# A change to a kernel

A Trainium2 kernel in Tile. Each change is traced through the code before it is run; then its result is given, and at the end why.

## The inputs

From the reference program:

~~~python
D_MODEL = 1024
BATCH = 1
SEQ = 256
DEPTH = 2
N_MIXERS = 2
N_POOL_GROUPS = 4
POOL_GROUP = D_MODEL // N_POOL_GROUPS
POOL_WINDOWS = (2, 4, 8, 16)
N_HEADS = 16
QK_NOPE = 64
QK_ROPE = 32
V_HEAD = 64
Q_LORA = D_MODEL // 4
KV_LORA = D_MODEL // 8
ROPE_THETA = 10000.0
D_FF = 11 * D_MODEL // 4
Q_BLOCK = 128
EPS = 1e-6
N_MOD = 9
N_POOL_LAYERS = (DEPTH + 1) // 2
N_MLA_LAYERS = DEPTH // 2
ATTN_SCALE = (QK_NOPE + QK_ROPE) ** -0.5
DEPTH_2 = 1
N_HEADS_A = 8
N_KV_HEADS_A = 2
HEAD_DIM_A = 64
IDX_HEADS = 8
IDX_DIM = 64
TOPK_MAX = 256
CONV_CH = 512
CONV_WIDTH = 31
N_MEM = 256
MEM_HEADS = 4
MEM_HEAD_DIM = 128
N_BRANCHES = 3
N_GROUPS = 4
EXPERTS_PER_GROUP = 8
N_EXPERTS = N_GROUPS * EXPERTS_PER_GROUP
TOP_K_INNER = 2
D_FF_EXPERT = 256
IN_COLS = sum(SPLIT_SIZES)
_drawn_inputs = setup_inputs
def setup_inputs(seed=0):
    out = dict(first_inputs(seed))
    for name, value in second_inputs(seed + 1).items():
        if name != "x":
            out[name + "_2"] = value
    return out
def setup_inputs(seed=0):
    import zlib
    import numpy as np
    out = dict(_drawn_inputs(seed))
    spreads = {}
    factors = {'pool_b': 2.883,
     'mla_q_norm': 4.269,
     'g_mix_2': 3.305,
     'b_gate_2': 8.0,
     'g_qa_2': 8.0,
     'g_ka_2': 8.0,
     'g_idx_k_2': 5.437,
     'conv_b_2': 8.0,
     'ln_g_2': 15.05,
     'ln_b_2': 37.712,
     'g_mem_2': 8.0,
     'g_qm_2': 8.0,
     'g_km_2': 8.0,
     'b_rg_2': 64.0,
     'b_re_2': 58.167,
     'g_ffn_2': 7.681}
    for name, (base, spread) in spreads.items():
        noise = np.random.default_rng([zlib.crc32(name.encode()), seed]).standard_normal(out[name].shape)
        drawn = base * np.exp(spread * noise) if base else spread * noise
        out[name] = __import__('jax').numpy.asarray(drawn.astype(out[name].dtype))
    for name, factor in factors.items():
        out[name] = (out[name] * factor).astype(out[name].dtype)
    return out
~~~

## The kernel

This version passes the check below. Parts that the changes do not touch are left out, as marked.

~~~python
from contextlib import ExitStack, contextmanager
import numpy as np
import concourse.bacc as bacc
import concourse.bass as bass
import concourse.tile as tile
from concourse import mybir
from concourse.bass_utils import run_bass_kernel_spmd
F32 = mybir.dt.float32
F32R = mybir.dt.float32r
AF = mybir.ActivationFunctionType
OP = mybir.AluOpType
AX = mybir.AxisListType
PSUM = bass.MemoryType.PSUM
S = 256
D = 1024
KT = D // 128
# ... lines 17 to 24 left out
GATE = 6
FILL = 4, 5, 6
WHOLE = 18
LINEAR = (0, 1), (2, 3), (4,), (5,), (6,), (7,), ()
SHARE = 2
SINGLE = 1000
# ... lines 31 to 33 left out
SCORES = 3, 5
ORDERS = "q q f s q d p q s d b", "q q f q d a q a d b"
WARM = 2, 2, 4, 2, 8
MAN = {mybir.EngineType.PE, mybir.EngineType.SP}
UNIT = 1024
BLK = 3 * UNIT
def late_units(l, s):
    out = [(c, l, s, j) for j in range(4) for c in "gu"] + [("o", l, s, 0)]
    for j in range(4, NJ):
        out += [("o", l, s, j - 3), ("g", l, s, j), ("u", l, s, j)]
    return out + [("o", l, s, NJ - i) for i in (3, 2, 1)]
# ... lines 45 to 51 stand in the diff
    return [units[i:i + 3] for i in range(0, len(units), 3)]
def spread(main, extra, first, last):
    out, k = list(main[:first]), 0
    for i in range(first, len(main)):
        want = min(len(extra), (i - first + 1) * len(extra) // (last - first))
        out += extra[k:want] + [main[i]]
        k = want
    return out
def mla_units():
    u = [("li", q) for q in range(4)] + [("ur", 0), ("un", 0), ("un", 1), ("uk", 0), ("uk", 1)]
    return u + [("uv", 0), ("uv", 1)] + [("mo", k) for k in range(8)]
def memory_units():
    return [("mem", 0), ("mem", 1)] + [("mk", q) for q in range(4)] + [("mv", q) for q in range(4)]
def mix_units():
    u = [("kv", q) for q in range(3)] + [(n, q) for n in ("qi", "qm", "qa") for q in range(4)]
    u += [("cv", i) for i in (0, 4, 1, 5, 2, 6, 3, 7)]
    u += [("br", 2, k) for k in range(4)] + [("gt", 16 + k) for k in range(8)]
    u += [("gt", k) for k in range(8)] + [("br", 0, k) for k in range(4)]
    u += [("gt", 8 + k) for k in range(8)] + [("br", 1, k) for k in range(4)]
    return u + [("wo", k) for k in range(8)]
def moe_blocks():
    out = [[("rt", 0)]]
    for e in range(N_EXP):
        out.append([("eu", e, q) for q in range(3)])
        out.append([("eu", e, 3)] + ([("ed", e - 2, 0), ("ed", e - 2, 1)] if e > 1 else []))
    return out + [[("ed", N_EXP - i, 0), ("ed", N_EXP - i, 1)] for i in (2, 1)]
def first_steps():
    return [(w[0], int(w[1:] or 0)) for w in FIRST.split()]
def first_unit(step, k):
    return {"s": [("ada", 0, KT + k)], "h": [("ada", 0, k)], "p": [("adp", 0, k)]}.get(step, [])
def plan():
    main, u = late_units(0, 0), []
    for step, k in first_steps():
        u += main[2 * k:2 * k + 2] if step == "c" else first_unit(step, k)
    u += spread(main[8:], ada_units(0, 16, 64), *SPREAD)
    u += [("pw", 0), ("pw", 1), ("pm", 0), ("pm", 1)]
# ... lines 88 to 93 left out
def packed(w, per):
# ... lines 95 to 97 left out
    for q in range(0, k, per):
# ... lines 99 to 101 left out
        out.append(u)
# ... lines 103 to 105 left out
def pool_window():
# ... lines 107 to 109 left out
    for g, w in enumerate(WINDOWS):
        lo, hi = np.clip(t - w // 2, 0, S), np.clip(t + w // 2, 0, S)
        cnt[g] = hi - lo
        m[:, g] = (t[:, None] >= lo) & (t[:, None] < hi)
# ... lines 114 to 116 left out
def unit_array(u, a):
# ... lines 118 to 126 left out
    if k == "adp":
# ... lines 128 to 133 left out
    if k == "pw":
        w = a["pool_w"][0][2 * u[1]:2 * u[1] + 2]
        return w.reshape(2, 2, 128, 256).transpose(2, 0, 1, 3).reshape(128, UNIT)
    if k == "pm":
# ... lines 138 to 140 left out
    if k in ("ur", "un"):
        w = a["mla_w_uq"][0]
        if k == "ur":
# ... lines 144 to 157 left out
    if k in ("kv", "qi", "qa", "qm", "cv", "gt"):
# ... lines 159 to 167 left out
        o = (1352 if k == "cv" else 2888) + u[1] * 128
# ... lines 169 to 176 left out
    if k == "rt":
# ... lines 178 to 197 left out
def col_array(a):
    out = []
    for name, w in COLS:
        out.append(np.reshape(a[name], (w, 128)).T)
    i = [n for n, _ in COLS].index("conv_w_2")
# ... lines 203 to 245 left out
class Feed:
    def __init__(self, b, stream, blocks, raw_bufs, unit_bufs):
        self.b, self.nc, self.stream, self.blocks = b, b.nc, stream, blocks
        self.R, self.U = raw_bufs, unit_bufs
        self.raw = [b.keep.tile([128, BLK], F32, name=f"raw{i}") for i in range(self.R)]
        self.hi, self.lo = (list(a) for a in zip(*(self.places(s) for s in range(self.U))))
# ... lines 252 to 258 left out
        for _ in range(min(self.R, len(blocks))):
            self.load()
    def load(self):
        i = self.loaded
        if i < len(self.blocks):
            n = len(self.blocks[i]) * UNIT
            step = UNIT if i < SINGLE else n
# ... lines 266 to 272 left out
    def src(self, k):
        i, q, _ = self.units[k]
        assert i < self.loaded
        return self.raw[i % self.R][:, q * UNIT:(q + 1) * UNIT]
    def can(self):
# ... lines 278 to 280 left out
        i, _, u = self.units[k]
# ... lines 282 to 310 left out
        for _ in range(n):
# ... lines 312 to 335 left out
    def more(self, pool, n):
        for s in range(self.U, self.U + n):
            for c, a in (("hi", self.hi), ("lo", self.lo)):
                a.append(pool.tile([128, UNIT], F32R, name=f"w{c}{s}"))
# ... lines 340 to 343 left out
    def whole(self, u):
        k = self.until(u)
        return self.src(k), lambda: self.finish(k)
    def as_float(self, u):
        s = self.slot_of[self.place[u]]
        a = [self.b.keep.tile([128, UNIT], F32, name=f"wf{c}", tag=f"w{c}{s}") for c in ("hi", "lo")]
        self.hi[s] = self.lo[s] = None
        return a
    def release(self, u):
        s = self.slot_of[self.place[u]]
        if self.hi[s] is None:
            self.hi[s], self.lo[s] = self.places(s)
        self.open.append(s)
    def places(self, s):
        return [self.b.keep.tile([128, UNIT], F32R, name=f"w{c}{s}", tag=f"w{c}{s}") for c in ("hi", "lo")]
    def held(self, u):
        s = self.slot_of[self.place[u]]
        return self.hi[s], self.lo[s]
COMMON = ("sqa", "sq", "sqh", "z", "ry", "gc", "shc", "scc", "rc", "rce")
class Build:
    def __init__(self, tc, ins, keep, psum):
        self.tc, self.nc, self.ins, self.keep = tc, tc.nc, ins, keep
        banks = [psum.tile([128, 512], F32, name=f"bank{i}") for i in range(8)]
        self.F, self.Y = banks[:4], banks[4:]
# ... lines 368 to 379 left out
        self.gate = []
# ... lines 381 to 391 left out
    def silu_c(self):
# ... lines 393 to 395 left out
        for k in range(KT):
            nc.tensor.matmul(self.Y[2 + k // 4][:, (k % 4) * 128:(k % 4 + 1) * 128], c[:, k:k + 1].to_broadcast([128, 128]),
                             self.const("ident"), start=k % 4 == 0, stop=True, skip_group_check=True)
        return lambda: [nc.scalar.copy(self.sc[:, i * 512:(i + 1) * 512], self.Y[2 + i]) for i in range(2)]
# ... lines 400 to 407 left out
    def streams(self, pool):
        self.stream = lambda name, dtype: pool.tile([128, KT, 258], dtype, name=name, tag=name)
        self.hh, self.hl = self.stream("hh", F32R), self.stream("hl", F32R)
        self.r = pool.tile([128, S], F32, name="r")
        for h in (self.hh, self.hl):
# ... lines 413 to 425 left out
    def behind(self):
        with ExitStack() as st:
            for i in self.gate:
# ... lines 429 to 436 left out
    def t(self, name, shape, dtype=F32, bufs=2, tag=None):
        if name in self.rings:
            self.rings[name].append(self.rings[name].pop(0))
            return self.rings[name][-1]
        pool = self.base if name in COMMON else self.tmp
        kw = {} if tag is None else {"tag": tag}
        return pool.tile([128] + list(shape), dtype, name=name, bufs=bufs, **kw)
    def ada_unit(self, u, raw):
        _, l, t = u
        self.nc.vector.scalar_tensor_tensor(raw, raw, 1.0, self.sc, op0=OP.mult, op1=OP.mult,
                                            accum_out=self.mod[l][:, t:t + 1])
    def mods(self, l, s, which, k=0, n=KT):
        o = s * 24 + which * 8 + k
        self.feed.until(("ada", l, o + n - 1))
        return self.mod[l][:, o:o + n], self.col("ada_b", l * 72 + o, n)
    def pre_cols(self, l, s, k=0, n=KT, into=None):
        nc = self.nc
        sh, sca = into or (self.t("shc", [KT]), self.t("scc", [KT]))
        a, b = sh[:, k:k + n], sca[:, k:k + n]
        m, bb = self.mods(l, s, 1, k, n)
        nc.vector.tensor_add(b, m, bb)
        nc.vector.scalar_tensor_tensor(b, b, 1.0, self.col("norm_g", (l * 6 + 2 * s) * 8 + k, n),
                                       op0=OP.add, op1=OP.mult)
        m, bb = self.mods(l, s, 0, k, n)
        nc.vector.tensor_add(a, m, bb)
        return sh, sca
    def post_cols(self, l, s, weight):
# ... lines 464 to 467 left out
        nc.vector.tensor_scalar(g, g, 1.0, weight, op0=OP.add, op1=OP.mult)
        nc.vector.tensor_mul(g, g, self.col("norm_g", (l * 6 + 2 * s + 1) * 8, 8))
        return g
    def rsqrt(self, v, n, name="rq"):
        nc = self.nc
        e, r = self.t(name + "e", [n]), self.t(name, [n])
        self.summed = nc.vector.tensor_scalar(e, v, EPS, None, op0=OP.add)
        nc.gpsimd.tensor_tensor(r, e, self.const("mhalf")[:, :n], op=OP.pow)
        return r
    def rstd_cols(self, parts, bank, const):
        nc, o = self.nc, self.const(const)
        for i, p in enumerate(parts):
            for b in range(2):
                nc.tensor.matmul(bank[:, b * 128:(b + 1) * 128], p[:, b * 128:(b + 1) * 128], o,
                                 start=b == 0 and i == 0, stop=i == len(parts) - 1, skip_group_check=True)
        return self.rsqrt(bank[:, 0:256:128], 2, "rc")
    def spread_cols(self, rc, bank, out=None):
        nc = self.nc
        for t in range(2):
            nc.tensor.matmul(bank[:, t * 128:(t + 1) * 128], rc[:, t:t + 1].to_broadcast([128, 128]),
                             self.const("ident"), start=t == 0, stop=True, skip_group_check=True)
        if out is not None:
# ... lines 490 to 508 left out
    def mm3(self, out, w, x, start, stop):
        nc = self.nc
        for i, (a, b) in enumerate(((w[0], x[0]), (w[1], x[0]), (w[0], x[1]))):
            nc.tensor.matmul(out, a, b, start=start and i == 0, stop=stop and i == 2,
                             skip_group_check=True)
    def split(self, hi, lo, src):
        self.nc.scalar.copy(hi, src)
        return self.nc.vector.tensor_sub(lo, src, hi.bitcast(F32))
    def split_scaled(self, hi, lo, src, scale):
        a = self.nc.scalar.activation(hi, src, AF.Copy, scale=scale)
        return a, self.nc.vector.scalar_tensor_tensor(lo, src, scale, hi.bitcast(F32), op0=OP.mult, op1=OP.subtract)
    def pair(self, name, shape, src, bufs=2):
        hi, lo = self.t(name + "h", shape, F32R, bufs), self.t(name + "l", shape, F32R, bufs)
        self.split(hi, lo, src)
        return hi, lo
    def h_at(self, k, c=slice(0, S)):
# ... lines 525 to 533 stand in the diff
        with self.tc.issue_after(after.ins):
            self.nc.scalar.activation(self.t("func", [1]), self.col("norm_g"), func)
# ... lines 536 to 542 stand in the diff
        both = self.tc.manual_schedule(engines={mybir.EngineType.DVE, mybir.EngineType.Activation})
        if rc is None:
# ... lines 545 to 574 stand in the diff
            self.gate = []
        fill[1]()
    def ffn(self, l, s, pre=None):
        nc, f, F, Y = self.nc, self.feed, self.F, self.Y
        w, act = {}, {}
        def bank(j):
            return F[j % 4]
        def pairs(j):
            return (F[2 * j:2 * j + 2] if j < 2 else Y[2 * (j % 2):2 * (j % 2) + 2])
        def take(j):
            for c in "gu":
                w[c, j] = f.take((c, l, s, j))
        def part(j, i, k):
            c = slice(k * 128, (k + 1) * 128)
            wt = w["gu"[i], j]
            if pre:
                out, x, start = pairs(j)[i][:, :258], self.h_at(k, slice(0, 258)), k == 0
            else:
                out, x, start = bank(j)[:, i * S:(i + 1) * S], self.h_at(k), k == 0 and i == 0
            self.mm3(out, (wt[0][:, c], wt[1][:, c]), x, start, k == KT - 1)
        def evac(j):
            sg, av = self.t("sg", [S]), self.t("av", [S])
            if pre:
                sw, gu = self.t("sw", [2]), self.t("gu", [2, S])
                for i in range(2):
                    ps = pairs(j)[i]
                    nc.scalar.copy(sw[:, i:i + 1], ps[:, S:S + 1])
                    nc.vector.tensor_mul(gu[:, i], ps[:, :S], self.r)
                nc.scalar.activation(sg, gu[:, 0], AF.Silu, bias=sw[:, 0:1])
                nc.vector.scalar_tensor_tensor(av, gu[:, 1], sw[:, 1:2], sg, op0=OP.add, op1=OP.mult)
# ... lines 605 to 607 left out
            act[j] = self.pair("a", [S], av, 3)
        def gemm2(j):
            wt = f.take(("o", l, s, j))
            a = act.pop(j)
            for d in range(KT):
                c = slice(d * 128, (d + 1) * 128)
                self.mm3(self.yt(d), (wt[0][:, c], wt[1][:, c]), a, j == 0 and d % 2 == 0, j == NJ - 1)
            f.free()
        if pre:
            for j in range(2):
                take(j)
            for k in range(KT):
                for j in range(2):
                    for i in range(2):
                        part(j, i, k)
# ... lines 623 to 625 left out
            rc = self.rstd_cols(parts, Y[2], "o1024")
            for i in range(2):
                for k in range(KT):
                    part(2, i, k)
                if i == 0:
                    self.spread_cols(rc, Y[3], self.r)
            f.free(2)
            take(3)
            for i in range(2):
                for k in range(KT):
                    part(3, i, k)
            f.free(2)
            self.gate = [self.summed]
            self.Y, self.F = F, Y
        else:
            self.first_chunks(take, part)
# ... lines 642 to 644 left out
        for j in range(4, NJ):
# ... lines 646 to 648 left out
            for k in range(KT):
                for i in range(2):
                    part(j, i, k)
# ... lines 652 to 658 left out
    def shift_column(self, k):
        w, done = self.feed.whole(("adp", 0, k))
        out = self.Y[2][:, k:k + 1]
        for i in range(KT):
            self.nc.tensor.matmul(out, w[:, i * 128:(i + 1) * 128], self.cc[:, i:i + 1], start=i == 0, stop=i == KT - 1,
                                  skip_group_check=True)
        done()
        return out
    def first_chunks(self, take, part):
        nc, f = self.nc, self.feed
        xr, one = self.t("xr", [KT, S], bufs=1), self.t("one", [KT], bufs=1)
        z = {}
        def modulated(k, sh, sca):
            z[k] = self.t("z", [S], bufs=2)
            for out in (self.h_at(k)[0], z[k]):
                nc.scalar.activation(out, xr[:, k], AF.Identity, bias=sh, scale=sca)
        def products(k, js):
            for j in js:
                for i in range(2):
                    part(j, i, k)
        with self.tc.manual_schedule(engines={mybir.EngineType.DVE, mybir.EngineType.Activation}):
            nc.vector.tensor_scalar(one, self.col("ada_b", KT, KT), 1.0, None, op0=OP.add)
# ... lines 681 to 684 left out
            for step, k in first_steps():
                if step == "q":
                    rc = self.rstd_cols(parts, self.Y[0], "o1024")
                elif step == "r":
                    self.spread_cols(rc, self.Y[1], self.r)
                elif step == "c":
                    take(k)
                elif step == "p":
                    shift = self.shift_column(k)
                else:
                    f.until(first_unit(step, k)[0])
                    shift = self.mod[0][:, k:k + 1]
                if waiting is not None:
                    hi, lo = self.h_at(waiting)
                    nc.vector.tensor_sub(lo, z.pop(waiting), hi.bitcast(F32))
                    products(waiting, chunks)
                    ready.append(waiting)
                    waiting = None
                if step == "c":
                    for q in ready:
                        products(q, [k])
                    chunks.append(k)
                if step in "hp":
                    sh, sca = self.t("sh0", [1]), self.t("sc0", [1])
                    nc.vector.tensor_mul(xr[:, k], self.x[:, k], self.r)
                    nc.vector.tensor_scalar(sca, self.mods(0, 0, 1, k, 1)[0], one[:, k:k + 1], self.col("norm_g", k),
                                            op0=OP.add, op1=OP.mult)
                    nc.vector.tensor_add(sh, shift, self.col("ada_b", k))
                    modulated(k, sh, sca)
                    waiting = k
            hi, lo = self.h_at(waiting)
            nc.vector.tensor_sub(lo, z.pop(waiting), hi.bitcast(F32))
            products(waiting, chunks)
        f.free(8)
    def yt(self, d):
        return self.Y[d // 2][:, (d % 2) * S:(d % 2 + 1) * S]
    def y2(self, q):
        return self.Y[q].rearrange("p (a b) -> p a b", a=2)
# ... lines 723 to 734 stand in the diff
        tok = [slice(0, 128), slice(128, 256)]
        G = (F[2], F[3]), (Y[0], Y[1])
        sw = self.t("psw", [2, 512], bufs=1)
        for q in range(2):
            nc.scalar.copy(sw[:, q], F[q])
        rcount = self.t("rcount", [4, S], bufs=1)
        nc.scalar.dma_start(rcount, self.ins["rcount"])
        bs = self.t("pbs", [KT], bufs=1)
        nc.vector.tensor_mul(bs, self.col("pool_b", 0, 8), self.col("pool_scale", 0, 8))
# ... lines 744 to 764 stand in the diff
        def mean(g):
            for d in range(2):
                for b in range(2):
                    c = slice(b * 128, (b + 1) * 128)
                    nc.tensor.matmul(total[:, c], sq[g][:, d, c], self.const("o1024"), start=g == 0 and d == 0 and b == 0,
                                     stop=g == 3 and d == 1, skip_group_check=True)
        for g in range(4):
# ... lines 772 to 782 stand in the diff
                last = nc.vector.scalar_tensor_tensor(y[:, k], ps[:, d * S:(d + 1) * S], self.col("pool_scale", k),
                                                      rcount[:, g], op0=OP.mult, op1=OP.mult)
                nc.scalar.activation(sq[g][:, d], y[:, k], AF.Square, bias=bs[:, k:k + 1])
        self.gate = [last]
# ... lines 787 to 795 stand in the diff
        nc = self.nc
        if isinstance(table, str):
            tab = self.const(table).rearrange("p (c t h) -> p c t h", c=2, t=2)
            table = [[tab[:, c, t] for c in range(2)]] * 2
        wide = lambda a: a[:, None, :].to_broadcast([128, heads, half])
        x = src[:, :, :half], src[:, :, half:]
        for c, op in ((0, OP.subtract), (1, OP.add)):
            a, b = (self.t(n, [256], bufs=self.rope_bufs, tag=n)[:, :heads * half].rearrange("p (h d) -> p h d", h=heads)
                    for n in ("ra", "rb"))
            nc.vector.tensor_mul(a, x[c], wide(table[c][0]))
            nc.vector.tensor_mul(b, x[1 - c], wide(table[1 - c][1]))
            nc.vector.tensor_tensor(out[:, :, c * half:(c + 1) * half], a, b, op=op)
    def softmax(self, src, cols):
# ... lines 809 to 813 left out
        for b in range(2):
            nc.scalar.activation(p[:, b], src[:, b], AF.Exp, bias=nb[:, b:b + 1], scale=cols[:, b:b + 1],
                                 accum_out=sm[:, b:b + 1])
        nc.vector.reciprocal(rs, sm)
        for b in range(2):
            if b < self.share:
                nc.scalar.activation(p[:, b], p[:, b], AF.Copy, scale=rs[:, b:b + 1])
# ... lines 821 to 823 left out
    def by_key(self, p, bank):
        pt = bank.rearrange("p (a b) -> p a b", a=2)
        for kt in range(2):
            for b in range(2):
                self.transposed(pt[:, kt, b * 128:(b + 1) * 128], p[:, b, kt * 128:(kt + 1) * 128])
        out = self.t("pt", [2, S], bufs=self.pt_bufs)
        self.nc.scalar.copy(out, pt)
# ... lines 831 to 834 left out
    def mla_shift(self):
        def piece(n):
            for q in (2 * n, 2 * n + 1):
                w = self.feed.take(("li", q), True)
                for k in (2 * q, 2 * q + 1):
                    c = slice((k % 2) * 416, (k % 2 + 1) * 416)
                    self.mm3(self.F[0][:, :416], self.shift_at(k), (w[0][:, c], w[1][:, c]), k == 0, k == KT - 1)
        return lambda: piece(0), lambda: piece(1)
    def mla(self):
        nc, f, F, Y = self.nc, self.feed, self.F, self.Y
        tok = [slice(0, 128), slice(128, 256)]
        parts = self.squares(self.xs, 2)
        for k in range(KT):
            w = f.held(("li", k // 2))
            rhs = tuple(p[:, (k % 2) * 416:(k % 2 + 1) * 416] for p in w)
            for out, x in ((F[1], self.h_at(k, tok[0])), (F[2], self.h_at(k, tok[1]))):
                self.mm3(out[:, :416], x, rhs, k == 0, k == KT - 1)
            if k % 2:
                f.release(("li", k // 2))
            if k == 2:
                f.until(("uk", 1))
            if k == KT - 2:
                rc = self.rstd_cols(parts, F[3], "o1024")
                self.gate = [self.summed]
                f.until(("uv", 0))
        two = lambda name, shape: tuple(self.t(name + c, shape, F32R, 1) for c in "hl")
# ... lines 861 to 864 left out
        nc.scalar.copy(sw, F[0][:, :416])
        self.table(AF.Exp, self.squared)
        for c in (slice(0, 256), slice(256, 416)):
            for t in range(2):
                nc.vector.scalar_tensor_tensor(lat[:, t, c], F[1 + t][:, c], rc[:, t:t + 1], sw[:, c],
                                               op0=OP.mult, op1=OP.add)
# ... lines 871 to 873 left out
        for c in range(2):
            nc.scalar.activation(cqT[:, c], Y[0][:, c * S:(c + 1) * S], AF.Copy, scale=self.col("mla_q_norm", c))
        ss = self.t("lss", [2, 2], bufs=1)
        jk = self.t("ljk", [S], bufs=1)
        for i, (c, n) in enumerate(((slice(256, 384), 128), (slice(0, 256), 256))):
            for t in range(2):
                nc.scalar.activation(jk[:, :n], lat[:, t, c], AF.Square, scale=float(n) ** -0.5,
                                     accum_out=ss[:, i, t:t + 1])
        rr = self.rsqrt(ss.rearrange("p a b -> p (a b)"), 4)
        nc.vector.tensor_scalar(rq, rr[:, 2:4], ATT_SCALE, None, op0=OP.mult)
        w, done = f.whole(("ur", 0))
        for t in range(2):
            for k in range(2):
                nc.tensor.matmul(Y[2 + t], cqT[:, k, tok[t]], w[:, k * 512:(k + 1) * 512], start=k == 0, stop=k == 1)
# ... lines 888 to 894 left out
        for t in range(2):
# ... lines 896 to 898 left out
            twice = kr[:, t][:, None].to_broadcast([128, 2, 32])
            self.split(k2[:, t, :, 0], k2[:, t, :, 1], twice)
        for t in range(2):
            self.transposed(Y[1][:, tok[t]], kv[:, t])
        self.split(*kvT, Y[1][:, :S])
# ... lines 904 to 908 left out
        nc.scalar.copy(krT, Y[1][:, S:])
# ... lines 910 to 918 left out
        for h in range(19):
# ... lines 920 to 928 left out
            if h < 16:
                self.gate = [st.scores(h)]
# ... lines 931 to 947 left out
    def attend_stages(self, kv, cqT, kvT, krT, qr, rq):
        b, nc, f = self, self.nc, self.feed
        F, Y = self.F, self.Y
        tok = [slice(0, 128), slice(128, 256)]
        un = [f.whole(("un", k)) for k in range(2)]
# ... lines 953 to 955 left out
        of = lambda w, h: tuple(a[:, (h % 8) * 128:(h % 8 + 1) * 128] for a in w[h // 8])
        class Stages:
            def qn(self, m, bank=QN):
                c = slice(m * 128, (m + 1) * 128)
                for k in range(2):
                    nc.tensor.matmul(bank[:, :S], un[k][0][:, c], cqT[:, k], start=k == 0, stop=k == 1)
# ... lines 962 to 986 left out
            def scores(self, h):
                ps, q = S2[h % 2], ql[h // 2]
                for t in range(2):
                    out = ps[:, t * S:(t + 1) * S]
                    b.mm3(out, (q[0][:, h % 2, tok[t]], q[1][:, h % 2, tok[t]]), kvT, t == 0, False)
                    nc.tensor.matmul(out, qt[h // 2][:, h % 2, tok[t]], krT, start=False, stop=True,
                                     skip_group_check=True)
# ... lines 994 to 1027 left out
    def whole_tile(self, ps, unit, x, start=True):
        w, done = self.feed.whole(unit)
        for k in range(KT):
            self.nc.tensor.matmul(ps, w[:, k * 128:(k + 1) * 128], x[k], start=start and k == 0, stop=k == KT - 1,
                                  skip_group_check=True)
# ... lines 1033 to 1039 left out
    def mem_unit(self, k, src):
        nc, u = self.nc, self.feed.units[k][2]
        s = self.feed.slot_of[k]
        hi, lo = self.feed.hi[s], self.feed.lo[s]
# ... lines 1044 to 1047 left out
        for i in (0, 2):
            first = u[1] == 0 and i == 0
# ... lines 1050 to 1053 left out
    def mem_products(self, name, banks):
# ... lines 1055 to 1057 left out
        def part(q):
# ... lines 1059 to 1091 left out
    def turn_tiles(self, dst, src, banks, scale=None):
        for q in range(2):
# ... lines 1094 to 1100 left out
            else:
                _, last = self.split_scaled(*parts, banks[q], scale)
        return last
    def mixer(self, rc, rcm):
        nc, f, F, Y = self.nc, self.feed, self.F, self.Y
        tok = [slice(0, 128), slice(128, 256)]
# ... lines 1107 to 1130 left out
        def gate(k, bank):
            ps = bank[:, (k % 2) * S:(k % 2 + 1) * S]
            if 16 <= k < WHOLE:
                self.whole_tile(ps, ("gt", k), xn)
            else:
                self.feature_tile(ps, ("gt", k), xp)
            nc.scalar.activation(self.gates[:, k % 8], ps, AF.Tanh, scale=0.5, bias=hb[:, k:k + 1])
        def gated(dst, q):
# ... lines 1139 to 1228 left out
        with self.phase("late"):
            oa = two("oa", [4, S], "C")
            bias, ident = self.t("bias", [2, S], F32R, 1), self.t("identr", [128], F32R, 1)
# ... lines 1232 to 1234 left out
            def scores(i):
# ... lines 1236 to 1240 left out
                nc.tensor.matmul(ps, ident, bias.rearrange("p a b -> p (a b)"), start=False, stop=True,
                                 skip_group_check=True)
                p[i] = self.softmax(ps.rearrange("p (a b) -> p a b", a=2), rqa[:, :, i])
            def values(i):
# ... lines 1245 to 1247 left out
                for kt in range(2):
                    nc.tensor.matmul(out, vp[g][:, kt], a[:, kt], start=g == 0 and kt == 0, stop=g == 1 and kt == 1,
                                     skip_group_check=True)
# ... lines 1251 to 1254 left out
            hi, lo = self.stream("hl", F32R), self.stream("hh", F32R)
# ... lines 1256 to 1278 left out
            F = self.F
# ... lines 1280 to 1351 left out
        self.whole_tile(bank[:, half * S:(half + 1) * S], ("cv", i + 4 * half), x, not half)
# ... lines 1353 to 1372 left out
        nc.scalar.activation(ps, ps, AF.Relu, scale=0.125)
# ... lines 1374 to 1384 left out
        for _ in range(8):
# ... lines 1386 to 1394 left out
    def conv_norm(self, y, squares, ob, bank, bank2, fill):
# ... lines 1396 to 1407 left out
        rc = self.rstd_cols(sq, bank2, "o512")
# ... lines 1409 to 1419 left out
    def first_of(self, v, shape, name):
        nc = self.nc
        m, c, lo = self.small(name + "m", shape[:-1]), self.small(name + "c", shape), self.small(name + "l", shape[:-1])
# ... lines 1423 to 1441 left out
        for i, step in enumerate(steps):
# ... lines 1443 to 1447 left out
        for step in steps:
# ... lines 1449 to 1454 left out
        ps = O[2][:, :2 * N_EXP]
        nc.tensor.matmul(ps[:, :N_EXP], self.const("before"), mask[:, 0], start=True, stop=True, skip_group_check=True)
        nc.tensor.matmul(ps[:, N_EXP:], self.const("ones"), mask[:, 0], start=False, stop=False, skip_group_check=True)
        nc.tensor.matmul(ps[:, N_EXP:], self.const("before"), mask[:, 1], start=False, stop=True, skip_group_check=True)
# ... lines 1459 to 1461 left out
    def weights(self, gl, og, gm, o1, m1, o2, m2):
        nc = self.nc
        ng, gs, ge = self.small("rng", [2]), self.small("rgs", [2]), self.small("rge", [2, 4])
# ... lines 1465 to 1488 left out
        ps = O[2][:, :2 * N_EXP]
        nc.tensor.matmul(ps, self.const("ones"), n.rearrange("p t e -> p (t e)"), start=True, stop=True)
        nl = self.small("nl", [1])
        nc.vector.tensor_reduce(nl, ps, axis=AX.X, op=OP.add)
        nc.vector.tensor_copy(self.n_late, nl)
    def moe(self):
        nc, f, O, B = self.nc, self.feed, self.Y, self.F
        tok = [slice(0, 128), slice(128, 256)]
# ... lines 1497 to 1506 left out
        def slots(lo, hi):
            e, n = slice(lo, hi), hi - lo
            for t in range(2):
                last = nc.vector.tensor_tensor(
# ... lines 1511 to 1513 left out
        with self.phase("route"):
# ... lines 1515 to 1524 left out
            with self.tc.manual_schedule(engines={mybir.EngineType.DVE, mybir.EngineType.Activation}):
# ... lines 1526 to 1545 left out
                rc = self.rstd_cols(parts, O[1], "o1024")
# ... lines 1547 to 1570 left out
    def experts(self, h2, oh, rows, then):
        nc, f, O, B = self.nc, self.feed, self.Y, self.F
        xt, yb = {}, {}
        Y = B[2:]
# ... lines 1575 to 1588 left out
        def up(e, q):
# ... lines 1590 to 1598 left out
            if q == 3:
                us[e] = self.t("us", [512], bufs=2)
                nc.scalar.copy(us[e], B[e % 2])
# ... lines 1602 to 1607 left out
        def fold(e):
            ts = B[e % 2].rearrange("p (a b) -> p a b", a=4)
            for i in range(4):
                nc.tensor.matmul(ts[:, i], us[e][:, i * 128:(i + 1) * 128], self.const("fold"),
                                 start=i == 0, stop=True, skip_group_check=True)
# ... lines 1613 to 1616 left out
            self.split(act[e % 2][0][:, :, o], act[e % 2][1][:, :, o], av)
        def place(p, G):
            sel = self.t("sel", [2, 2, SLOTS], F32R, 2)
            ident = self.const("ident")[:, :2 * N_EXP].rearrange("p (a e) -> p a e", a=2)[:, :, 2 * p:2 * p + 2]
            nc.scalar.copy(sel, ident[:, :, :, None].to_broadcast([128, 2, 2, SLOTS]))
            sel = sel.rearrange("p a e s -> p a (e s)")
            for i, (c, part) in enumerate(((1, 0), (0, 0), (0, 1))):
                nc.tensor.matmul(G[:, S * (i > 0):S * (i > 0) + S], sel[:, c], rows[part], start=i == 0, stop=i != 1,
                                 skip_group_check=True)
            s, c = self.t("sct", [S], F32R, 2), self.t("scw", [1], bufs=2)
            nc.vector.tensor_scalar(s, G[:, :S], self.const("slot"), None, op0=OP.is_equal)
            nc.vector.scalar_tensor_tensor(self.t("scj", [S], bufs=1), G[:, S:], 1.0, s.bitcast(F32), op0=OP.mult, op1=OP.mult,
                                           accum_out=c)
            return s, c
        def down(e, i):
            w = f.take(("ed", e, i))
            a = act[e % 2]
            for n, (x, y) in enumerate(((0, 0), (1, 0), (0, 1))):
# ... lines 1635 to 1642 left out
        def weigh(p, h):
# ... lines 1644 to 1646 left out
            yh, yl = self.hh[:, q, o:o + 128], self.hl[:, q, o:o + 128]
            y4 = Y[h].rearrange("p (a b) -> p a b", a=4)
            nc.scalar.activation(yh, y4, AF.Copy, scale=c)
            nc.vector.scalar_tensor_tensor(yl, y4, c, yh.bitcast(F32), op0=OP.mult, op1=OP.subtract)
        def scatter(p, h):
            o = (p % 2) * 128
            for d in range(4 * h, 4 * h + 4):
                out = O[d // 2][:, (d % 2) * S:(d % 2 + 1) * S]
                for i, y in enumerate((self.hh, self.hl)):
                    nc.tensor.matmul(out, y[:, d, o:o + 128], placed[p][0], start=p == 0 and d % 2 == 0 and i == 0,
                                     stop=p == N_EXP // 2 - 1 and i == 1, skip_group_check=True)
        self.gate = []
# ... lines 1659 to 1664 left out
        orders = [o.split() for o in ORDERS] * (N_EXP // 2)
        orders += "f d p d".split(), "d d s s".split(), "s s".split()
# ... lines 1667 to 1687 left out
    def overflow(self, h2, late, blocks):
# ... lines 1689 to 1703 left out
        for e in range(N_EXP):
# ... lines 1705 to 1709 left out
            nc.tensor.matmul(cw, self.const("ident")[:, e:e + 1].to_broadcast([128, 128]), lT, start=True, stop=True)
            for m in range(4):
                out = B[2 + m // 2][:, (m % 2) * S:(m % 2 + 1) * S]
                for k in range(KT):
                    c = (k % 2) * 512 + m * 128
                    nc.tensor.matmul(out, w[:, k // 2, c:c + 128], hT[:, k], start=m % 2 == 0 and k == 0,
                                     stop=k == KT - 1, skip_group_check=True)
# ... lines 1717 to 1720 left out
            nc.vector.tensor_mul(a, a, cw[:, None, :].to_broadcast([128, 2, S]))
            for i in range(2):
                for d in range(KT):
                    out = O[d // 2][:, (d % 2) * S:(d % 2 + 1) * S]
                    nc.tensor.matmul(out, w[:, 4 + i, d * 128:(d + 1) * 128], a[:, i],
                                     start=e == 0 and i == 0 and d % 2 == 0, stop=e == N_EXP - 1 and i == 1,
                                     skip_group_check=True)
# ... lines 1728 to 1734 left out
def body(tc, ins, out, stop=None):
    nc = tc.nc
    with tc.tile_pool(name="keep", bufs=1) as keep, tc.tile_pool(name="ps", bufs=1, space=PSUM) as psum, \
# ... lines 1738 to 1743 left out
                nc.sync.dma_start(out[:, 2 * q:2 * q + 2], o)
        b.streams(t0)
        rcx, rcm = t0.tile([128, 2], F32, name="rcx"), t0.tile([128, 2], F32, name="rcm")
        b.memsq = t0.tile([128, 2, S], F32, name="memsq")
        b.msq = t0.tile([128, 2, S], F32, name="msq")
        with tc.tile_pool(name="t1", bufs=1) as b.base:
            b.tmp = b.base
            b.first_loads(b.base)
            b.feed = Feed(b, ins["stream"], plan(), 3, 6)
            with b.phase("f0"):
                b.feed.more(b.tmp, EXTRA)
# ... lines 1755 to 1775 stand in the diff
                b.ffn(0, 1, pre)
            pre = step(0, 2, 0.5, b.y2, ("u", 1, 0, 1))
            if stop == "x3":
                return dump(b.xs)
            with b.phase("f2"):
                b.ffn(1, 0, pre)
            step(1, 0, 0.5, b.y2, ("li", 3), b.mla_shift())
            if stop == "x4":
                return dump(b.xs)
            with b.phase("mla"):
                b.mla()
                pre = step(1, 1, 1.0, b.y2, ("u", 1, 1, 1))
            if stop == "x5":
                return dump(b.xs)
            with b.phase("f3"):
                b.ffn(1, 1, pre)
            F, Y = b.F, b.Y
# ... lines 1793 to 1795 left out
            def fill2():
                for part in mk[2:] + mv:
                    part()
            b.post(b.y2, b.post_cols(1, 2, 0.5), b.col("g_mix_2", 0, 8), (mk[1], fill2), False)
# ... lines 1800 to 1811 left out
        with tc.tile_pool(name="t3", bufs=1) as b.base:
# ... lines 1813 to 1818 left out
            blocks = [ins["stream"][i] for i in range(len(b.feed.blocks))]
            with b.phase("late"), tc.If(nc.values_load(b.n_late[0:1, 0:1], min_val=0, max_val=2 * S) > 0):
                b.overflow(h2, late, blocks[-2 * N_EXP - 2:])
def layout(a):
# ... lines 1823 to 1825 left out
    for i, blk in enumerate(p):
        for q, u in enumerate(blk):
            st[i, :, q * UNIT:(q + 1) * UNIT] = unit_array(u, a)
    tiles = lambda x: np.ascontiguousarray(x.T.reshape(KT, 128, S).transpose(1, 0, 2))
    out = {
        "stream": st,
# ... lines 1832 to 1850 left out
~~~

## The check

Each version is built for the chip and then run in the instruction-level simulator with its race detector on. The run must end, and the outputs must be finite and agree with the reference within bounds. A version can fail by a data race, a semaphore race, a deadlock, NaN or inf, wrong values, a read of memory that it has not written, or a refusal by the build. The simulator fills memory that was never written with NaN and refuses most reads of bytes that still belong to an earlier tile. Tile gives a tile its slot at its first write; tiles of one tag take their slots in the order in which the code first writes them, while other ready work may be reordered; a deadlock over slots is found when the kernel is built.

## Change 1, to the kernel above

~~~diff
--- before.py
+++ after.py
@@ -45,7 +45,7 @@
 def ada_units(l, lo, hi):
     return [("ada", l, t) for t in range(lo, hi)]
 def is_whole(u):
-    return u[0] in ("adp", "cv", "rt", "ur", "un") or u[0] == "gt" and 16 <= u[1] < WHOLE
+    return u[0] in ("adp", "pw", "cv", "rt", "ur", "un") or u[0] == "gt" and 16 <= u[1] < WHOLE
 def needs_place(u):
     return u[0] != "ada" and not is_whole(u)
 def threes(units):
@@ -525,9 +525,12 @@
         return self.hh[:, k, c], self.hl[:, k, c]
     def shift_at(self, k):
         return tuple(h[:, k, S:S + 1].to_broadcast([128, 128]) for h in (self.hh, self.hl))
-    def shift_cols(self, sh):
+    def shift_cols(self, sh, whole=False):
         nc = self.nc
         sh = sh[:, :, None]
+        if whole:
+            nc.vector.tensor_copy(self.hw[:, :, S:S + 1], sh)
+            return
         nc.scalar.copy(self.hh[:, :, S:S + 1], sh)
         nc.vector.tensor_sub(self.hl[:, :, S:S + 1], sh, self.hh[:, :, S:S + 1].bitcast(F32))
     def table(self, func, after):
@@ -536,7 +539,7 @@
     def warm(self, n, bank):
         for _ in range(n):
             self.nc.tensor.matmul(bank[:, :S], self.const("ones"), self.con[:, :S], start=True, stop=True)
-    def post(self, y2, g, sca, fill=(), gated=True, rc=None):
+    def post(self, y2, g, sca, fill=(), gated=True, rc=None, bias=None, whole=False):
         nc = self.nc
         self.gate = []
         fill = fill or (lambda: self.warm(WARM[0], self.F[3]), lambda: self.warm(WARM[1], self.F[2]))
@@ -545,30 +548,35 @@
             rc = self.rstd_cols(self.squares(y2, 2), self.F[2], "o1024")
         fill[0]()
         ry = self.t("ry", [S], bufs=1)
-        gy = self.t("gy", [S], bufs=1)
-        nc.scalar.activation(gy, y2(0)[:, 0], AF.Copy, scale=g[:, 0:1])
+        if bias is None:
+            y0 = self.t("gy", [S], bufs=1)
+            nc.scalar.copy(y0, y2(0)[:, 0])
         self.table(AF.Silu, self.squared)
         self.spread_cols(rc, self.F[3])
         z = {}
         def lo_part(k):
-            hi, lo = self.h_at(k)
-            d = nc.vector.scalar_tensor_tensor(lo, self.x[:, k], sca[:, k:k + 1], hi.bitcast(F32),
-                                               op0=OP.mult, op1=OP.subtract)
-            self.gate += [d] * (k == GATE)
+            if not whole:
+                hi, lo = self.h_at(k)
+                d = nc.vector.scalar_tensor_tensor(lo, self.x[:, k], sca[:, k:k + 1], hi.bitcast(F32),
+                                                   op0=OP.mult, op1=OP.subtract)
+                self.gate += [d] * (k == GATE)
         with both:
             for k in range(KT):
                 z[k] = self.t("z", [S], bufs=2)
+                r = ry if k else self.F[3][:, :S]
+                y = y2(k // 2)[:, k % 2]
+                if bias is None:
+                    nc.vector.tensor_mul(z[k], y if k else y0, r)
+                else:
+                    nc.vector.scalar_tensor_tensor(z[k], y, bias[:, k:k + 1], r, op0=OP.add, op1=OP.mult)
                 if k == 0:
-                    nc.vector.tensor_mul(z[k], gy, self.F[3][:, :S])
                     nc.scalar.copy(ry, self.F[3][:, :S])
-                else:
-                    nc.vector.scalar_tensor_tensor(z[k], y2(k // 2)[:, k % 2], g[:, k:k + 1], ry,
-                                                   op0=OP.mult, op1=OP.mult)
                 if k > 1:
                     lo_part(k - 2)
-                nc.vector.tensor_add(self.x[:, k], self.x[:, k], z[k])
-                a = nc.scalar.activation(self.h_at(k)[0], self.x[:, k], AF.Copy, scale=sca[:, k:k + 1])
-                self.gate += [a] * (k == 0)
+                d = nc.vector.scalar_tensor_tensor(self.x[:, k], z[k], g[:, k:k + 1], self.x[:, k], op0=OP.mult, op1=OP.add)
+                a = nc.scalar.activation(self.hw[:, k, :S] if whole else self.h_at(k)[0], self.x[:, k], AF.Copy,
+                                         scale=sca[:, k:k + 1])
+                self.gate += [a] * (k == 0) + [d] * (whole and k == GATE)
             lo_part(KT - 2)
             lo_part(KT - 1)
         if not gated:
@@ -723,12 +731,14 @@
     def pool_part(self, out, x, kt):
         g, k = kt // 2, kt % 2
         c = ((g % 2) * 2 + k) * 256
-        self.mm3(out[g // 2][:, (g % 2) * S:(g % 2 + 1) * S], x,
-                 tuple(p[:, c:c + 256] for p in self.feed.held(("pw", g // 2))), g % 2 == 0 and k == 0, k == 1)
+        self.nc.tensor.matmul(out[g // 2][:, (g % 2) * S:(g % 2 + 1) * S], x, self.pool_w[g // 2][0][:, c:c + 256],
+                              start=g % 2 == 0 and k == 0, stop=k == 1, skip_group_check=True)
     def pool_shift(self):
+        self.hw, self.pool_w = self.stream("hh", F32), {}
         def piece(q):
+            self.pool_w[q] = self.feed.whole(("pw", q))
             for kt in range(4 * q, 4 * q + 4):
-                self.pool_part(self.F[:2], self.shift_at(kt), kt)
+                self.pool_part(self.F[:2], self.hw[:, kt, S:S + 1].to_broadcast([128, 128]), kt)
         return lambda: piece(0), lambda: piece(1)
     def pool(self):
         nc, f, F, Y = self.nc, self.feed, self.F, self.Y
@@ -744,21 +754,22 @@
         parts = self.squares(self.xs, 2)
         for kt in range(KT):
             for t in range(2):
-                self.pool_part(G[t], self.h_at(kt, tok[t]), kt)
+                self.pool_part(G[t], self.hw[:, kt, tok[t]], kt)
             if kt == 2:
                 f.until(("u", 0, 1, 0))
             if kt % 4 == 3:
-                f.release(("pw", kt // 4))
+                self.pool_w[kt // 4][1]()
             if kt == KT - 2:
                 rc = self.rstd_cols(parts, Y[2], "o1024")
+        self.hh = self.stream("hh", F32R)
+        nc.vector.memset(self.hh[:, :, S + 1:].bitcast(F32), 0.0)
         self.warm(WARM[4], Y[3])
-        gs = [(self.t(f"ps{t}h", [2, 512], F32R, 1), self.t(f"ps{t}l", [2, 512], F32R, 1)) for t in range(2)]
+        gs = []
         for q in range(2):
-            v = [self.t("pg", [512], bufs=2) for _ in range(2)]
+            v = [self.t("pg%d" % t, [512], bufs=2) for t in range(2)]
             for t in range(2):
                 nc.vector.scalar_tensor_tensor(v[t], G[t][q], rc[:, t:t + 1], sw[:, q], op0=OP.mult, op1=OP.add)
-            for t in range(2):
-                self.split(gs[t][0][:, q], gs[t][1][:, q], v[t])
+            gs.append([self.pair(f"ps{t}", [512], v[t], 1) for t in range(2)] if q else [[a] for a in v])
         pm = [f.take(("pm", t))[0] for t in range(2)]
         y, sq = self.t("py", [KT, S], bufs=1), {}
         total = Y[0]
@@ -772,11 +783,13 @@
             ps = (Y[3], F[0], F[1], Y[2])[g]
             for d in range(2):
                 for t in range(2):
-                    for i in range(2):
+                    part = gs[g // 2][t]
+                    to = pm[t][:, g * S:(g + 1) * S]
+                    for i, a in enumerate(part):
                         c = (g % 2) * S + d * 128
-                        nc.tensor.matmul(ps[:, d * S:(d + 1) * S], gs[t][i][:, g // 2, c:c + 128],
-                                         pm[t][:, g * S:(g + 1) * S], start=d == 0 and t == 0 and i == 0,
-                                         stop=t == 1 and i == 1, skip_group_check=True)
+                        nc.tensor.matmul(ps[:, d * S:(d + 1) * S], a[:, c:c + 128], to if g > 1 else to.bitcast(F32),
+                                         start=d == 0 and t == 0 and i == 0, stop=t == 1 and i == len(part) - 1,
+                                         skip_group_check=True)
             sq[g] = self.t("psq", [2, S], bufs=4)
             for d in range(2):
                 k = 2 * g + d
@@ -787,9 +800,7 @@
         for g in range(4):
             mean(g)
         f.free(2)
-        for k in range(KT):
-            nc.scalar.activation(y[:, k], y[:, k], AF.Identity, bias=bs[:, k:k + 1])
-        return y, self.rsqrt(total[:, 0:256:128], 2, "rc")
+        return y, bs, self.rsqrt(total[:, 0:256:128], 2, "rc")
     def transposed(self, out, src):
         self.nc.tensor.transpose(out, src, self.const("ident"))
     def rope(self, out, src, table, t, heads, half):
@@ -1755,21 +1766,21 @@
                 b.ffn(0, 0)
             if stop == "ffn0":
                 return dump(b.y2)
-            def step(l, s, weight, y2, first, fill=(), rc=None):
+            def step(l, s, weight, y2, first, fill=(), rc=None, bias=None, whole=False):
                 b.feed.until(first)
                 g = b.post_cols(l, s, weight)
                 l, s = (l, s + 1) if s < 2 else (l + 1, 0)
                 pre = b.pre_cols(l, s)
-                b.shift_cols(pre[0])
-                b.post(y2, g, pre[1], fill, rc=rc)
+                b.shift_cols(pre[0], whole)
+                b.post(y2, g, pre[1], fill, rc=rc, bias=bias, whole=whole)
                 return pre
-            pre = step(0, 0, 0.5, b.y2, ("pm", 1), b.pool_shift())
+            pre = step(0, 0, 0.5, b.y2, ("pm", 1), b.pool_shift(), whole=True)
             b.later_loads(b.squared)
             if stop == "x1":
                 return dump(b.xs)
             with b.phase("pool"):
-                y, rc = b.pool()
-                pre = step(0, 1, 1.0, lambda q: y[:, 2 * q:2 * q + 2], ("u", 0, 1, 1), rc=rc)
+                y, bias, rc = b.pool()
+                pre = step(0, 1, 1.0, lambda q: y[:, 2 * q:2 * q + 2], ("u", 0, 1, 1), rc=rc, bias=bias)
             if stop == "x2":
                 return dump(b.xs)
             with b.phase("f1"):
~~~

### Trace

1. Hunks in order.
- `is_whole` gains `"pw"`: pool weights stay as raw F32 and take no hi/lo slot.
- `shift_cols` gets a `whole` branch writing `self.hw[:, :, S:S+1]`.
- `post` gets `bias` and `whole`. The scale by `g` moves from the z step into the x update, `gy` becomes a plain copy, and `lo_part` is skipped for `whole`.
- `pool_part` becomes one fp32 matmul. `pool_shift` makes `hw` under tag "hh" and fills `pool_w`.
- `pool` reads `hw`, finishes raw units in place of slot releases, makes a new `self.hh`, and memsets its tail column. Tags `pg0`/`pg1` replace `pg`, and `gs` is re-laid.
- The window matmuls run F32 for groups 0 and 1, F32R for 2 and 3.
- The final bias pass over `y` is dropped and `bs` is returned.
- `step` passes `bias` and `whole` through.

2. Is `hw` bound before use? `step(0, 0, 0.5, b.y2, ("pm", 1), b.pool_shift(), whole=True)` evaluates `b.pool_shift()` as an argument, so `self.hw` exists before `shift_cols` runs. `hw` is [128, 8, 258] F32. `shift_cols` writes column 256; the `post` loop writes `self.hw[:, k, :S]` for k = 0, 3, 7 and all between. Column 257 is never written. Readers use `S:S+1` in `piece` and `tok[t]` in `pool`, columns 0..256 only. Nothing unwritten is read.

3. The original `hh` is last read by the gemm1 products of `ffn(0, 0)`, issued before `step`. The first write of `hw` is the `tensor_copy` in `shift_cols`; it waits for those matmuls. Does anything touch the old `self.hh` after that? In `post` with `whole`, `lo_part` is guarded by `if not whole` and the activation picks `hw`, since the conditional does not evaluate `h_at`. `pool_part` takes `hw`. So the old tile has no later access, and no cycle forms. F32 and F32R here have equal size through `bitcast`.

4. The third tile: `self.hh = self.stream("hh", F32R)` comes after the kt loop, whose kt = 7 matmuls are the last readers of `hw`. Its first write is the memset of `S + 1:`, column 257. That column is needed because `ffn` with `pre` reads `slice(0, 258)`. Column 256 comes from `shift_cols(pre[0], False)` in step(0,1), and columns 0..255 from `self.h_at(k)[0]`. All 258 columns are written before `b.ffn(0, 1, pre)`. `hl` is never replaced here, so the tail it carried into the unchanged ffn reads stays in place.

5. Are the raw weights still in place when read? `piece(0)` calls `feed.whole(("pw", 0))`, which returns `self.src(k)` and a finish closure; that is run at kt = 3 and 7 by `self.pool_w[kt // 4][1]()`, after the last reads in code. `step` first runs `until(("pm", 1))`, and at kt = 2 `until(("u", 0, 1, 0))` runs with both pw units unfinished. Three raw blocks hold nine units. From pw0 through pw1, pm0, pm1, g0, u0 there are six if lines 88 to 93 put nothing between; even from the third place of a block that ends at unit eight. This fits within three loaded blocks. Whether finish keeps an out-of-order finished block from triggering a load over pw's buffer sits in left-out lines 266 to 272. The visible mla code holds `un` by `whole` in the same manner while later units are converted. The finish rule is unseen, so this remains a residual risk.

6. Layout of the raw unit: `unit_array` gives [p, group-of-2, k, 256], flattened to 1024. `c = ((g % 2) * 2 + k) * 256` reaches 0, 256, 512, 768. For kt = 0: g = 0, c = 0, bank out[0], columns 0..255, start true. kt = 2: g = 1, c = 512, columns 256..511, start false. kt = 7: g = 3, k = 1, c = 768, out[1], stop. The start at g even, k = 0 clears the bank's bits once, so the g odd half overwrites first; the Trainium skill's PSUM page states that a matmul without the clear flag overwrites where the bit is clear. Both operands are F32, the moving width 256, and the broadcast stationary column is [128, 128].

7. `gs` and the window matmuls. q = 0 gives `[[v0], [v1]]`; q = 1 gives two (hi, lo) pairs. `gs[g // 2][t]`: g = 0 and 1 read `v[t]` with F32 and `to.bitcast(F32)`, both F32; g = 2 and 3 read F32R with F32R. Column c = 0, 128, 256, 384 stays inside 512. Stop falls at `len(part) - 1`, which is i = 0 or 1. `pm` was already used by its hi part alone, and the bitcast reads the same stored values. Tags pg0 and pg1 have two buffers each: q = 0's stays live to g = 1, and q = 1's takes the second. The `ps` tiles shrink from 16 KiB to 8 KiB and pg grows by 4 KiB, a net decrease.

8. The algebra of `post`. Before: z = y·g·r, x += z. Now z = y·r, then `x = z*g + x`; equal. With bias: z = (y + bs)·r, while `y` leaves the pool without bias; the old pass added `bs` to `y`. The mean squares use `bias=bs[:, k:k + 1]` inside Square, as before. Values agree.

9. Operand legality on VectorE. The skill's PSUM page says a second PSUM tensor input reads as zeros. Case bias None, k = 0: `y0` SBUF, `r` PSUM F[3]. k = 1 to 7: `y` PSUM, `ry` SBUF. Case bias, k = 0: `y` SBUF, F[3] PSUM; later both SBUF. Never two in PSUM. `ry` is written by ACT at k = 0 before z[1] reads it in code, and z[0] and that copy both read the F[3] bank under Tile's same-bank ordering. The x update reads and writes the same elements at matching positions, and `g` is a per-partition SBUF scalar.

10. Lifetimes: `bs` and `y` live in phase "pool", and step(0,1) sits inside that `with`. `z` has two buffers, each read only by its own k's update. The gate keeps `a` at k = 0 and, for `whole`, `d` at k = 6, where `d` is the x update; `lo_part`'s own `d` is local. The direct `b.post(..., (mk[1], fill2), False)` call still matches the positional order.

11. Weighing: every new name is written before it is read, bank use is unchanged, values are algebraically equal, and precision in the pool products does not fall. The riskiest new access is the raw pw read across kt = 4 to 7 after `until(("u", 0, 1, 0))`; it is closed on the printed lines by finish being called only at kt = 3 and 7, with the finish rule itself unseen. The forecast is a pass.

Verdict before the run: it passes the check (chance of passing: 82 in 100).

### Result

The version passed the check.

## Why change 1 passed

A near version read memory that it had not written, or went out of bounds:

~~~text
RuntimeError: Attempt to read data for sbuf tensor hh_2500 (id: 197) accessed memory that's potentially conflicting with
  - hh_78 (line 409, 
~~~

From that version to this one:

~~~diff
--- before.py
+++ after.py
@@ -763,4 +763,5 @@
                 rc = self.rstd_cols(parts, Y[2], "o1024")
         self.hh = self.stream("hh", F32R)
+        nc.vector.memset(self.hh[:, :, S + 1:].bitcast(F32), 0.0)
         self.warm(WARM[4], Y[3])
         gs = []
~~~

The easiest place to break is column 257 of the stream tile. `self.stream` makes [128, KT, 258] tiles with the name as the tag, so `self.hh = self.stream("hh", F32R)` after the `kt` loop of `pool` is a new tile over bytes used before.

Its other columns are refilled: `shift_cols` writes column 256 and the activation on `self.h_at(k)[0]` writes 0 to 255. Yet `ffn` with `pre` passes `self.h_at(k, slice(0, 258))` to the matmuls, so column 257 is read too. `nc.vector.memset(self.hh[:, :, S + 1:].bitcast(F32), 0.0)` writes exactly that column.

The near version differs only by lacking this memset. Its message says a read of `hh_2500` met memory that conflicts with `hh_78`. Likely `hh_2500` is the new tile and `hh_78` the one first made in `streams`. The owner named is not the tile between, which fits: `hw` never writes column 257, so those bytes still belonged to `hh_78`. The rule comes from the stated check: most reads of bytes that still belong to an earlier tile are refused.

Only `ps[:, :S]` and `ps[:, S:S+1]` are used from these products in the printed lines, so the stale column would reach only an unused PSUM column; that is not run on a chip.

The trace in hindsight. Step 4 decided it: it named column 257, the 258-column read and the memset that writes it, which is the one line the near version lacks. Recounted: 0 to 255, 256 and 257 make 258.

Step 11 named the raw `pw` read as the riskiest new access; the evidence points to column 257 instead. Step 5 left the finish rule open because its lines are left out; the pass settles, for this run in the simulator, that the raw weights were intact when read. Step 4's remark on the tail of `hl` also rested on left-out lines.

To carry over. When a change gives a persistent tile a new allocation under its old tag, list every column that later reads cover, padding included, and find a write to each under the new tile.
